# Two-layer encoder with latent, neighbourhood and gated differential attention

A Trainium2 kernel in Tile, and a series of changes to it. Each change is traced through the code, then its result is given.

The kernel runs two layers over 1024 tokens of width 1024: modulated normalization, input projections, three attention branches, a gate and an output projection. Activations and weights are split into an F32R high part and a remainder, and the projections add the cross terms in PSUM. The modulation columns that are not needed at the start are computed by `ada_late`, taken one at a time from the list `late` while other work runs. The differential heads run as a loop of 32 items in which scores, transposes, value products and the staging of the next head's forms are interleaved with gate work from `stream`. Tiles rotate through tagged slots, four PSUM tags share the eight banks, and dependency tracking on tile accesses orders the engines, with `chain` and `tc.issue_after` adding issue order.

## The inputs

The reference program's inputs, by name, type and shape:

~~~text
x: float32 [1, 1024, 1024]
c: float32 [1, 1024]
ada_w: float32 [2, 1024, 3072]
ada_b: float32 [2, 3072]
norm_g: float32 [2, 1024]
w_in: float32 [2, 1024, 3360]
q_lat_g: float32 [2, 256]
w_uq: float32 [2, 256, 576]
kv_lat_g: float32 [2, 128]
w_ukv: float32 [2, 128, 768]
mla_q_g: float32 [2, 96]
mla_k_g: float32 [2, 96]
na_q_g: float32 [2, 64]
na_k_g: float32 [2, 64]
na_rpb: float32 [2, 6, 15, 31]
diff_q_g: float32 [2, 32]
diff_k_g: float32 [2, 32]
lam_q1: float32 [2, 32]
lam_k1: float32 [2, 32]
lam_q2: float32 [2, 32]
lam_k2: float32 [2, 32]
subln_g: float32 [2, 64]
w_out: float32 [2, 1024, 1024]
~~~

## The kernel

This version passes the check below. Parts that the changes do not touch are left out, as marked.

~~~python
import math
from contextlib import ExitStack
from functools import partial
import numpy as np
import concourse.bass as bass
import concourse.tile as tile
from concourse import mybir
from concourse.masks import make_identity
from concourse._compat import with_exitstack
F32 = mybir.dt.float32
F32R = mybir.dt.float32r
AF = mybir.ActivationFunctionType
ALU = mybir.AluOpType
AX = mybir.AxisListType
S = 1024
D = 1024
NT = 8
EPS = 1e-6
NEG = -1.0e30
N_IN = 3360
C_LAT, C_NA, C_DIFF, C_GATE = 0, 416, 1568, 2336
MLA_H, NA_H, DIFF_H = 6, 6, 4
OPT = dict(
    T=2,
    hl=(1, 3, 5, 7, 9, 11, 13, 15),
    na=dict(lead=4, tlead=6, ahead=3, delay=0.0, step=0.0),
    late=((0, 8, 0, 12, 4), (0, 0, 0, 8, 0)),
    next=dict(banks="FOFOFOFO", lo=(0, 1, 2, 3)),
    norms=(((0, 2), "V"), ((2, 2), "G")), ropes=((0, 2), (2, 2)), nas=(4, 5), vafter=2,
    gate=dict(plan=(6,) * 8 + (3, 2, 3, 3) * 34, turn=(2, 3, 4, 6), stage=(1, 2, 3, 4), defer=1, ev="A"),
    mla=dict(order="nkqKQ", lat="V", p=3, lead=6, setup=0.0, ahead=2, delay=0.0, step=0.0, fstep=0.0, vlag=0.0),
    wo=dict(lead=13.0, step=1.4, dve=()),
)
NA_CHUNKS = [(0, 2), (0, 3), (1, 3), (2, 3), (3, 3), (4, 3), (5, 3), (6, 2)]
@with_exitstack
def hybrid_encoder_kernel(
    ctx: ExitStack,
    tc: tile.TileContext,
    x: bass.AP,
    c: bass.AP,
    ada_w: bass.AP,
    ada_b: bass.AP,
    norm_g: bass.AP,
    w_in: bass.AP,
    q_lat_g: bass.AP,
    w_uq: bass.AP,
    kv_lat_g: bass.AP,
    w_ukv: bass.AP,
    mla_q_g: bass.AP,
    mla_k_g: bass.AP,
    na_q_g: bass.AP,
# ... lines 52 to 65 left out
    depth: int = 2,
    taps: dict | None = None,
):
    nc = tc.nc
    V, A, G, PE = nc.vector, nc.scalar, nc.gpsimd, nc.tensor
    taps = taps or {}
    A.preload_act_table_set("natural_log_exp_and_others")
    cp = ctx.enter_context(tc.tile_pool(name="cp", bufs=1))
    bp = ctx.enter_context(tc.tile_pool(name="bp", bufs=1))
    ps_s = ctx.enter_context(tc.tile_pool(name="ps_s", bufs=2, space=bass.MemoryType.PSUM))
    ps_1 = ctx.enter_context(tc.tile_pool(name="ps_1", bufs=2, space=bass.MemoryType.PSUM))
    dp = ctx.enter_context(tc.tile_pool(name="dp", bufs=1, space=bass.MemoryType.DRAM))
    xmid = dp.tile([S, D], F32, name="xmid")
    nk_d = dp.tile([128, 8, 384], F32, name="nk_d")
    v_d = dp.tile([8, 128, 6, 128], F32, name="v_d")
    wq_d = dp.tile([128, 3072], F32, name="wq_d")
    rpb_pk = dp.tile([depth * NA_H * 15 + 3, 31], F32, name="rpb_pk")
    rpb_rep = dp.tile([depth * NA_H, 129 * 512], F32, name="rpb_rep")
    count = [0]
    def T(pool, tag, shape, dt=F32, bufs=1):
        count[0] += 1
        return pool.tile(shape, dt, tag=tag, name=f"{tag}_{count[0]}", bufs=bufs)
    class Ring:
        def __init__(self, views):
            self.views, self.i = views, 0
        def __call__(self):
            self.i += 1
            return self.views[(self.i - 1) % len(self.views)]
    def pbig(dt=F32):
        return T(bp, "Pb", [128, 4096], dt)
    def cut(t, *spans):
        return Ring([t[:, a:b] for a, b in spans])
    def rawtile(shape, dt=F32):
        return T(bp, "raw", shape, dt, bufs=2)
    def psS():
        return T(ps_s, "S", [128, 1024], F32, bufs=2)
    def psT():
        return T(ps_1, "T", [128, 512], F32, bufs=OPT["T"])
    def psF():
        return T(ps_1, "F", [128, 512], F32, bufs=1) if OPT["T"] < 3 else psT()
    def psO():
        return T(ps_1, "O", [128, 512], F32, bufs=1)
    def f(ap):
        return ap.bitcast(F32)
    def tap(name, ap):
        if name in taps:
            nc.sync.dma_start(taps[name], ap)
    def copy_act(o, i, scale=1.0):
        A.activation(o, i, AF.Copy, scale=scale)
    ident = T(cp, "ident", [128, 128])
# ... lines 116 to 126 left out
    def token_tiles(ap):
        return ap.rearrange("(r g c) d -> g r c d", g=8, c=8)
# ... lines 129 to 140 left out
    def new_hT():
        for th in range(2):
            if th == 0:
                hparts[0] = [(0, T(bp, "R0", [128, 8, 2, 512], F32R), 8)]
            else:
                hparts[1] = [(4 * i, T(bp, f"R1{i}", [128, 4, 2, 512], F32R), 4) for i in range(2)]
            hT[th] = [t[:, k] for _, t, n in hparts[th] for k in range(n)]
# ... lines 148 to 151 left out
    wraw = [rawtile([128, 1024]) for _ in range(2)] + [T(cp, "t4", [128, 1024]), stage[0][:, 2048:3328]]
    wraw = [t[:, 0:832].rearrange("p (k n) -> p k n", k=2) for t in wraw]
    stage = [stage[0][:, i * 1024:(i + 1) * 1024] for i in range(2)] + [stage[1][:, i * 1024:(i + 1) * 1024] for i in range(6)]
    araw = [T(bp, t, [128, 2, 8, 256]) for t in ("R11", "Pb")]
    araw = Ring([t[:, i] for t in araw for i in range(2)] + [t[:, 0:2].rearrange("p a (k n) -> p (a k) n", n=256) for t in n1] + [araw[1][:, 0]])
# ... lines 157 to 159 left out
    arow = aux[:, 512:1024]
    vT = [T(cp, f"vT{l}", [128, 48]) for l in range(depth)]
    mod = [T(cp, f"mod{l}", [128, 24]) for l in range(depth)]
    AT = [T(cp, f"AT{l}", [128, 8]) for l in range(depth)]
    def vec_a(l):
        vr = T(cp, "t2", [128, 640])[0:32, 0:128]
        nc.sync.dma_start(vr[0:24], ada_b[l].rearrange("(a b) -> a b", b=128))
        nc.sync.dma_start(vr[24:32], norm_g[l].rearrange("(a b) -> a b", b=128))
        pv = psT()
        PE.transpose(pv[:, 0:32], vr, ident[0:32, 0:32])
        V.tensor_copy(vT[l][:, 0:32], pv[:, 0:32])
    def vec_b(l):
        vr = T(cp, "t2", [128, 640])[0:8, 0:128]
# ... lines 173 to 179 left out
        for r0, src in ((5, na_q_g), (6, na_k_g), (7, subln_g)):
            for e in range(2):
                nc.sync.dma_start(vr[r0:r0 + 1, e * 64:(e + 1) * 64], src[l:l + 1])
        pv = psO()
        PE.transpose(pv[:, 0:8], vr, ident[0:8, 0:8])
        t = vT[l]
        V.tensor_copy(t[:, 32:40], pv[:, 0:8])
        V.tensor_mul(t[:, 40:41], t[:, 37:38], t[:, 38:39])
# ... lines 188 to 193 left out
    def ada_src(l, j0, nb):
        return ada_w[l].rearrange("(p k) n -> p k n", k=8)[:, :, j0 * 128:(j0 + nb) * 128]
    def ada_scale(l, j=slice(0, 8)):
        V.scalar_tensor_tensor(AT[l][:, j], mod[l][:, 8:16][:, j], 1.0, vT[l][:, 24:32][:, j], ALU.add, ALU.mult)
    def ada_load(i):
        raws = [araw() for _ in range(2)]
        for b in range(2):
            nc.sync.dma_start(raws[b], ada_src(0, 2 * i + 8 * b, 2))
        return raws
    def ada_first(i, raws):
        pm = psO()
        for b in range(2):
            for k in range(2):
                for g in range(4):
                    PE.matmul(pm[g * 32:g * 32 + 32, b * 256:(b + 1) * 256], ssp[:, g * 2 + k], raws[b][:, g * 2 + k],
                              start=(k == 0), stop=(k == 1), skip_group_check=True)
        copy_act(arow, pm)
        pm = psO()
        for j in range(4):
            PE.matmul(pm[:, j:j + 1], arow[:, j * 128:(j + 1) * 128], one, start=True, stop=True)
        for b in range(2):
            js = slice(2 * i + 8 * b, 2 * i + 8 * b + 2)
            V.tensor_tensor(mod[0][:, js], pm[:, 2 * b:2 * b + 2], vT[0][:, js], ALU.add)
        ada_scale(0, slice(2 * i, 2 * i + 2))
    def ada_late(l, j, raw):
        src = ada_src(l, j, 1)
        acc = T(cp, "acc", [128, 128], bufs=2)
        for k in range(8):
            if k % 4 == 0:
                nc.sync.dma_start(raw[:, k:k + 4], src[:, k:k + 4])
            if k == 0:
                V.tensor_scalar(acc, raw[:, 0], ssb[:, 0:1], None, ALU.mult)
            else:
                V.scalar_tensor_tensor(acc, raw[:, k], ssb[:, k:k + 1], acc, ALU.mult, ALU.add)
        pm = psO()
        PE.matmul(pm[:, 0:1], acc, one, start=True, stop=True)
        V.tensor_tensor(mod[l][:, j:j + 1], pm[:, 0:1], vT[l][:, j:j + 1], ALU.add)
    def rstd_newton(dst, ss, n, width):
        w = T(cp, "t2", [128, 640])
        v, y, t = w[:, 0:width], w[:, 128:128 + width], w[:, 256:256 + width]
        V.tensor_scalar(v, ss, 1.0 / n, EPS, ALU.mult, ALU.add)
        A.activation(y, v, AF.Ln)
        A.activation(y, y, AF.Exp, scale=-0.5)
        V.tensor_tensor(t, y, y, ALU.mult)
        V.tensor_tensor(t, t, v, ALU.mult)
        V.tensor_scalar(t, t, -0.5, 1.5, ALU.mult, ALU.add)
        V.tensor_tensor(dst, y, t, ALU.mult)
    def rms_scale(st):
        V.tensor_scalar(st[:, 1:2], st[:, 0:1], 1.0 / D, EPS, ALU.mult, ALU.add)
        A.activation(st[:, 2:3], st[:, 1:2], AF.Ln)
        A.activation(st[:, 2:3], st[:, 2:3], AF.Exp, scale=-0.5)
        V.scalar_tensor_tensor(st[:, 3:4], st[:, 2:3], st[:, 1:2], st[:, 2:3], ALU.mult, ALU.mult)
        V.tensor_scalar(st[:, 3:4], st[:, 3:4], -0.5, 1.5, ALU.mult, ALU.add)
        V.tensor_tensor(st[:, 4:5], st[:, 2:3], st[:, 3:4], ALU.mult)
    def norm_tile(l, tt, xt, xr, hbuf):
        h = hbuf.rearrange("p (k n) -> p k n", k=8)
        st = T(cp, "st", [128, 8], bufs=2)
        A.activation(h, xt.rearrange("p (k n) -> p k n", k=8), AF.Square, accum_out=st[:, 0:1])
        rms_scale(st)
        V.tensor_scalar(xr, xt, st[:, 4:5], None, ALU.mult)
        for k0 in (0, 4):
            ps = psT().rearrange("p (k n) -> p k n", k=4)
            for k in range(4):
                PE.transpose(ps[:, k], xr[:, (k0 + k) * 128:(k0 + k + 1) * 128], ident)
            for k in range(4):
                j = k0 + k
                A.activation(h[:, j], ps[:, k], AF.Identity, bias=mod[l][:, j:j + 1], scale=AT[l][:, j:j + 1])
        th, tq = tt // 4, tt % 4
        for k0, t, n in hparts[th]:
# ... lines 263 to 265 left out
            V.tensor_tensor(lo, h[:, k0:k0 + n], f(hi), ALU.subtract)
    def load_block(l, kp, c0, n, piece, raw=None, o=512, loaded=False, act=False, lo=()):
        raw = rawtile([128, 2, 512]) if raw is None else raw
        pieces = []
        if not loaded:
            nc.sync.dma_start(raw[:, :, 0:n], w_rows(l, kp, c0, n))
        for kk in range(2):
            p = piece()
            if act:
                copy_act(p[:, 0:n], raw[:, kk, 0:n])
            else:
                V.tensor_copy(p[:, 0:n], raw[:, kk, 0:n])
            (V if 2 * kp + kk in lo else G).tensor_tensor(p[:, o:o + n], raw[:, kk, 0:n], f(p[:, 0:n]), ALU.subtract)
            pieces.append((p[:, 0:n], p[:, o:o + n]))
        return pieces
    def load_chunk(l, c0, n, piece, raws=(None,) * 4, loaded=(), **kw):
        pieces = []
        for kp in range(4):
            pieces += load_block(l, kp, c0, n, piece, raws[kp], loaded=kp in loaded, **kw)
        return pieces
    def w_rows(l, kp, c0, n):
        return w_in[l, kp * 256:(kp + 1) * 256, c0:c0 + n].rearrange("(k p) n -> p k n", p=128)
    vec_a(0)
    w_sg = T(bp, "sg", [128, 8, 1024], F32R)
    w_ring = Ring([w_sg[:, i] for i in range(8)])
    w_first = [[None] * 8]
    def start_rms(tt):
        st = T(cp, "st", [128, 8], bufs=2)
        A.activation(psS(), x0[tt], AF.Square, accum_out=st[:, 0:1])
        rms_scale(st)
        V.tensor_scalar(x0[tt], x0[tt], st[:, 4:5], 0.0, ALU.mult, ALU.add)
    def start_turn(th, k):
        ps = psF() if k % 3 == 2 else psT()
        for t in range(4):
            PE.transpose(ps[:, t * 128:(t + 1) * 128], x0[th * 4 + t][:, k * 128:(k + 1) * 128], ident)
        copy_act(stage[k].rearrange("p (g r c) -> p g r c", g=8, c=8)[:, :, th * 8:th * 8 + 8],
                 ps.rearrange("p (r g c) -> p g r c", g=8, c=8))
    def start_mod(th, k):
        h = stage[k][:, th * 512:(th + 1) * 512]
        A.activation(hT[th][k][:, 0], h, AF.Identity, bias=mod[0][:, k:k + 1], scale=AT[0][:, k:k + 1])
        A.activation(h, h, AF.Identity, bias=mod[0][:, k:k + 1], scale=AT[0][:, k:k + 1])
        (G if (th * 8 + k) in OPT['hl'] else V).tensor_tensor(hT[th][k][:, 1], h, f(hT[th][k][:, 0]), ALU.subtract)
    def start_project(k, tts):
        w = w_first[0]
        for tt in tts:
            hi, lo = (hT[tt // 4][k][:, i, tt % 4 * 128:(tt % 4 + 1) * 128] for i in range(2))
            PE.matmul(banks[tt], hi, w[k][0], start=(k == 0), stop=False)
            PE.matmul(banks[tt], hi, w[k][1], start=False, stop=False)
            PE.matmul(banks[tt], lo, w[k][0], start=False, stop=(k == 7))
    for tt in range(8):
        nc.sync.dma_start(x0[tt], x_n[tt])
        start_rms(tt)
        if tt % 4 == 3:
            for k in range(8):
                start_turn(tt // 4, k)
    for i in range(4):
        raws = ada_load(i)
        w_first[0][2 * i:2 * i + 2] = load_block(0, i, C_LAT, 416, w_ring, wraw[i], act=True)
        ada_first(i, raws)
        if i == 0:
            new_hT()
            banks = [psS(), psS()]
            banks = [s[:, a:a + 416] for s in banks for a in (0, 512)] + [b()[:, 0:416] for b in (psT, psT, psF)]
        for k in (2 * i, 2 * i + 1):
            for th in (1, 0):
                start_mod(th, k)
            start_project(k, (4, 5, 6, 0, 1, 2, 3))
    vec_b(0)
    banks.append(psO()[:, 0:416])
    for k in range(8):
        start_project(k, (7,))
    ropet = T(cp, "rope", [128, 8, 32])
    for t in range(8):
        src = rope[:, t].rearrange("(r g c) n -> r c g n", r=2, c=8)
        for r in range(2):
            nc.scalar.dma_start(ropet[t * 16 + r * 8:t * 16 + r * 8 + 8], src[r])
    cmask = T(cp, "cmask", [128, 24])
    rmask = T(cp, "rmask", [128, 16])
    def na_masks():
        rm = T(cp, "t2", [128, 640])[:, 0:32]
        cm = lambda o, *ap: bass.AP(tensor=colmask.tensor, offset=colmask.offset + o, ap=[list(i) for i in ap])
        nc.sync.dma_start(cmask, cm(8 * 64, (0, 16), (64, 8), (1, 24)))
        for half in range(2):
            nc.sync.dma_start(rm[half * 64:(half + 1) * 64], cm(half * (48 * 64 + 32), (128, 8), (0, 8), (1, 32)))
        G.tensor_copy(rmask, rm.rearrange("p (j two) -> p j two", two=2)[:, :, 0])
    def rpb_pack():
        for i in range(depth):
            nc.scalar.dma_start(rpb_pk[i * NA_H * 15:(i + 1) * NA_H * 15], na_rpb[i, :, :, 48:79].rearrange("h a b -> (h a) b"))
        nc.scalar.dma_start(rpb_pk[depth * NA_H * 15:], na_rpb[0, 0, 0:3, 48:79])
    def rpb_copies(i):
        base, pk = rpb_rep[i], rpb_pk[i * 15:i * 15 + 1]
        for c, n, run in ((0, 7, 513), (7, 1, 536)):
            dst = bass.AP(tensor=base.tensor, offset=base.offset + 513 * c, ap=[[8 * 512 + 31, 16], [513, n], [1, run]])
            src = bass.AP(tensor=pk.tensor, offset=pk.offset, ap=[[0, 16], [0, n], [1, run]])
            nc.scalar.dma_start(dst, src)
    late = [(0, j) for j in range(16, 24)] + [(1, j) for j in range(24) if depth > 1]
    late_raw, evicted = [None], [None]
    def late_step(n=1):
        for _ in range(n):
            if late:
                if late_raw[0] is None:
                    late_raw[0] = Ring([T(cp, "t4", [128, 8, 128])])
                if evicted[0] is None:
                    ada_late(*late.pop(0), late_raw[0]())
                else:
                    with tc.issue_after(evicted[0].ins):
                        ada_late(*late.pop(0), late_raw[0]())
    for l in range(depth):
        lam_init = 0.8 - 0.6 * math.exp(-0.3 * l)
# ... lines 375 to 379 left out
        piece = Ring([Wsg[:, i] for i in range(8)] + [Wpb[:, i] for i in range(4)])
        piece.i = 8 * len(w_first)
        gpiece = Ring([Wpb[:, i] for i in range(4)])
        def proj_chunk(c0, n, evict, side=None, piece=piece, o=512, steps=8, banks=()):
            pieces = w_first.pop() if w_first else load_chunk(l, c0, n, piece, o=o)
            for tt in range(8):
                th, tq = tt // 4, tt % 4
                ps = (banks[tt] if tt < len(banks) else psT)()[:, 0:n]
                for k in range(8):
                    hi = hT[th][k][:, 0, tq * 128:(tq + 1) * 128]
                    lo = hT[th][k][:, 1, tq * 128:(tq + 1) * 128]
                    PE.matmul(ps, hi, pieces[k][0], start=(k == 0), stop=False)
                    PE.matmul(ps, hi, pieces[k][1], start=False, stop=False)
# ... lines 393 to 397 left out
        def sumsq(ps, n, dsts, there=False):
            sq = ps if there else T(cp, "t2", [128, 640])
            ins = A.activation(sq[:, 0:n], ps, AF.Square)
            for lo_, hi_, w, dst in dsts:
                V.tensor_reduce(dst, sq[:, lo_:hi_].rearrange("p (g w) -> p g w", w=w), AX.X, ALU.add)
            return ins
# ... lines 404 to 406 left out
        def ev_lat(tt, ps):
            evicted[0] = V.tensor_copy(nlat[:, tt], ps)
            sq = T(cp, "t2", [128, 640])
            for i, (a, b) in enumerate(((0, 256), (256, 384), (384, 416))):
                A.activation(sq[:, a:b], ps[:, a:b], AF.Square, accum_out=st_lat[:, i, tt:tt + 1])
# ... lines 412 to 431 left out
        for i, (a, b) in ((1, (256, 384)), (0, (0, 128)), (0, (128, 256))):
            src = nlat[:, :, a:b]
            G.tensor_tensor(src, src, rs_lat[:, i].unsqueeze(2).to_broadcast([128, 8, b - a]), ALU.mult)
        def rope_table(dst, gain, scale):
            cosb, sinb = ropet[:, :, 0:16], ropet[:, :, 16:32]
            for i, (tb, col, s) in enumerate(((cosb, 0, scale), (cosb, 16, scale), (sinb, 0, scale), (sinb, 16, -scale))):
                gcol = gain[:, col:col + 16].unsqueeze(1).to_broadcast([128, 8, 16])
                V.scalar_tensor_tensor(dst[:, :, i * 16:(i + 1) * 16], tb, s, gcol, ALU.mult, ALU.mult)
# ... lines 440 to 462 left out
        def latent_t(kc):
            pt = psS()
            for t in range(8):
                PE.transpose(pt[:, t * 128:(t + 1) * 128], nlat[:, t, kc * 128:(kc + 1) * 128], ident)
            return pt
# ... lines 468 to 484 left out
        def k_norm():
            V.tensor_tensor(st_k, st_k, st_lat[:, 2].unsqueeze(2).to_broadcast([128, 8, 6]), ALU.add)
            rstd_newton(rs_k.rearrange("p a b -> p (a b)"), st_k.rearrange("p a b -> p (a b)"), 96, 48)
            nc.sync.dma_start(nk_d, nk_t)
# ... lines 489 to 507 left out
        def ev_dv(tt, ps):
            copy_act(nd[:, tt, 512:768], ps)
# ... lines 510 to 514 left out
        def rope_src(side, h0, n):
            return nd[:, :, side * 256 + h0 * 64:side * 256 + (h0 + n) * 64].rearrange("p t (m d) -> p t m d", d=32)
# ... lines 517 to 533 left out
        def chain(fn):
            if chained[0] is None:
                ins = fn()
            else:
                with tc.issue_after(chained[0]):
                    ins = fn()
            chained[0] = ins.ins
        obox = {}
        events = []
        def at(key, *fns):
            for fn in fns:
                events.append((key, len(events), fn))
        def run_events():
            for _, _, fn in sorted(events, key=lambda e: e[:2]):
                fn()
            events.clear()
        def transpose_plain(src_cols, dst, n, act):
            pt = psT()
            for i in range(n):
# ... lines 553 to 559 left out
        def transpose_split(src_cols, hi4, lo4, n):
            pt = psT()
            for i in range(n):
                PE.transpose(pt[:, i * 128:(i + 1) * 128], src_cols(i), ident)
            pv = pt[:, 0:n * 128].rearrange("p (k n) -> p k n", n=128)
            copy_act(hi4, pv)
            V.tensor_tensor(lo4, pv, f(hi4), ALU.subtract)
# ... lines 567 to 586 left out
        def diff_form(h, i):
# ... lines 588 to 590 left out
            box = {}
            def stage():
                box["st"] = env["st"]()
                st = box["st"].rearrange("p (t a b d) -> p t a b d", t=8, a=2, b=2)
# ... lines 595 to 598 left out
                G.tensor_tensor(lo, s1, f(hi), ALU.subtract)
            def turn(th):
                if th == 0:
                    env["f"][h, side, m] = env["fr"]()
                ps = psT()
                def pe():
                    for t in range(4):
                        c = (th * 4 + t) * 128
                        ins = PE.transpose(ps.bitcast(F32R)[:, t * 128:(t + 1) * 128], box["st"][:, c:c + 128], identr)
                    return ins
                chain(pe)
                copy_act(env["f"][h, side, m][:, th * 512:(th + 1) * 512], ps)
                env["turned"] += th
            return stage, turn
        class DiffItem:
            def __init__(self, i):
                self.h, self.qt = i // 8, i % 8
                self.o = slice(64 * (i % 2), 64 * (i % 2) + 64)
                self.stt = T(cp, "sm", [128, 8], bufs=8)
            def scores(self, m):
                h, stt = self.h, self.stt
                q, k = env["f"][h, 0, m], env["f"][h, 1, m]
                ps = psS()
                def pe():
                    for a in range(2):
                        ins = PE.matmul(ps[:, a * 512:(a + 1) * 512], q[:, self.qt * 128:(self.qt + 1) * 128],
                                        k[:, a * 512:(a + 1) * 512], start=True, stop=True)
                    return ins
                chain(pe)
                V.tensor_reduce(stt[:, m:m + 1], ps, AX.X, ALU.max, negate=True)
                p = env["p1"][h] if m else env["p0"][h]()
                A.activation(p, ps.rearrange("p (k n) -> p k n", k=8), AF.Exp, bias=stt[:, m:m + 1],
                             accum_out=stt[:, 2 + m:3 + m])
                V.reciprocal(stt[:, 4 + m:5 + m], stt[:, 2 + m:3 + m])
                if m == 0:
                    G.tensor_scalar(p, p, stt[:, 4:5], 0.0, ALU.mult, ALU.add)
                    self.p = p
                else:
                    V.tensor_tensor(stt[:, 5:6], stt[:, 5:6], env["nlam"], ALU.mult)
                    V.scalar_tensor_tensor(self.p, p, stt[:, 5:6], self.p, ALU.mult, ALU.add)
            def turn(self):
                self.pt = env["pt"]()
                for kh in range(2):
                    ps = psT()
                    def pe():
                        for i in range(4):
                            ins = PE.transpose(ps[:, i * 128:(i + 1) * 128], self.p[:, kh * 4 + i], ident)
                        return ins
                    chain(pe)
                    copy_act(self.pt[:, kh * 4:kh * 4 + 4], ps.rearrange("p (k n) -> p k n", n=128))
        def diff_values(pair):
            v = nd[:, :, 512 + pair[0].h * 64:576 + pair[0].h * 64]
            qs = slice(pair[0].qt // 2 * 128, (pair[0].qt // 2 + 1) * 128)
            def pe():
                for k in range(8):
                    for it in pair:
                        ins = PE.matmul(env["O"][it.o, qs], v[:, k], it.pt[:, k], start=(k == 0), stop=(k == 7),
                                        skip_group_check=True)
                return ins
            chain(pe)
        def diff_norm(h):
            A.activation(env["tmp"][0], env["O"], AF.Square)
        def diff_norm2(h):
            y, O, e = env["tmp"][0], env["O"], h % 2
            own, other = slice(64 * e, 64 * e + 64), slice(64 - 64 * e, 128 - 64 * e)
            pss = psT()
            chain(lambda: PE.matmul(pss, blk, y, start=True, stop=True))
            A.activation(y, pss, AF.Ln, bias=epst, scale=1.0 / 64)
            A.activation(y, y, AF.Exp, scale=-0.5)
            V.tensor_tensor(y[own], O[own], y[own], ALU.mult)
            z = T(cp, "t2", [128, 640])[:, 0:512]
            V.tensor_tensor(z[own], O[other], y[other], ALU.mult)
            g = sg[own, 6 + h // 2].rearrange("p (t two n) -> p two t n", two=2, n=128)
            for half, w in ((e, y), (1 - e, z)):
                G.tensor_tensor(g[:, half], g[:, half], w[own].rearrange("p (t n) -> p t n", n=128), ALU.mult)
# ... lines 674 to 685 left out
        def gate_unit(j, th):
# ... lines 687 to 698 left out
            else:
                copy_act(g, ps)
            A.activation(w, g, AF.Exp, scale=-1.0)
            V.tensor_scalar(w, w, 1.0, 1.0e18, ALU.add, ALU.min)
            A.activation(w, w, AF.Ln)
            A.activation(w, w, AF.Exp, scale=-1.0)
            if j >= 6:
                V.scalar_tensor_tensor(g, g, vT[l][:, 42:43], w, ALU.mult, ALU.mult)
            else:
                G.tensor_tensor(g, g, w, ALU.mult)
            yield True
        def gate_stream(order):
            gate_weights(order[0])
            for i, j in enumerate(order):
                if i + 1 < len(order):
                    gate_weights(order[i + 1])
                else:
                    while env["turned"] < 4 * DIFF_H:
                        yield True
                    nq_weights()
                for th in range(2):
# ... lines 720 to 722 left out
        def gates(n):
            due[0] += n
            if due[1]:
                due[1] -= 1
                return
            while due[0] > 0:
                due[0] -= 1
                end = next(stream, stream)
                if end is stream or end:
                    due[1] = OPT["gate"]["defer"] - 1
                    return
        st_n = T(cp, "st_d", [128, 8, 16])[:, 0:6].rearrange("p a b -> p (a b)").rearrange("p (a b) -> p a b", b=12)
        rs_n = T(cp, "rs_d", [128, 8, 16])[:, 0:6].rearrange("p a b -> p (a b)").rearrange("p (a b) -> p a b", b=12)
        n1 = {}
        def nq_weights():
            n1["q"] = T(bp, "n1q", [128, 8, 384])
            raws = n1["q"].rearrange("p t n -> p (t n)").rearrange("p (i k n) -> p i k n", k=2, n=256)
            places = [t[:, i * 512:(i + 1) * 512] for t in env["st"].views for i in range(2)]
            places += [Wp[:, i * 512:(i + 1) * 512] for i in range(4)]
            n1["w"] = load_chunk(l, C_NA, 256, Ring(places), [raws[:, i] for i in range(4)], o=256)
        def nq_unit(tt):
            th, ts_ = tt // 4, slice(tt % 4 * 128, (tt % 4 + 1) * 128)
            ps = (psT if env["done"] else psF)()[:, 0:256]
            for k in range(8):
                for i, (a, b) in enumerate(((0, 0), (0, 1), (1, 0))):
                    chain(partial(PE.matmul, ps, hT[th][k][:, a, ts_], n1["w"][k][b], start=(k == 0 and i == 0),
                                  stop=(k == 7 and i == 2)))
                    if (k, i) != (7, 2):
                        yield
            V.tensor_copy(n1["q"][:, tt, 0:256], ps)
            sumsq(n1["q"][:, tt, 0:256], 256, [(0, 256, 64, st_n[:, tt, 0:4])])
            yield True
        env, due = diff_setup(), [0, 0]
        stream = gate_stream((6, 7, 0, 1, 2, 3, 4, 5))
        items = [DiffItem(i) for i in range(8 * DIFF_H)]
        forms_of = [[diff_form(h, i) for i in range(4)] for h in range(DIFF_H)]
        plan = list(OPT["gate"]["plan"])
        for i in range(4):
            stage, turn = forms_of[0][i]
            stage()
            gates(plan.pop(0))
            turn(0)
            gates(plan.pop(0))
            turn(1)
        n = len(items)
        for i in range(-1, n + 1):
            q, nxt = i % 8, forms_of[i // 8 + 1] if 0 <= i < 8 * DIFF_H - 8 else None
            if i + 1 < n:
                items[i + 1].scores(0)
            gates(plan.pop(0))
            if i + 1 < n:
                items[i + 1].scores(1)
            gates(plan.pop(0))
            if i > 1 and i % 2 == 0:
                diff_values(items[i - 2:i])
            gates(plan.pop(0))
            if nxt and q in OPT["gate"]["stage"]:
                nxt[OPT["gate"]["stage"].index(q)][0]()
            if 0 <= i < n:
                items[i].turn()
            gates(plan.pop(0))
            if nxt and q in OPT["gate"]["turn"]:
                for th in range(2):
                    nxt[OPT["gate"]["turn"].index(q)][1](th)
            if i > 0 and i % 8 == 0:
                diff_norm(i // 8 - 1)
            if i > 1 and i % 8 == 1:
                diff_norm2(i // 8 - 1)
        gates(16)
        diff_norm2(DIFF_H - 1)
        env["done"] = True
        while next(stream, stream) is not stream:
            pass
        tap(f"sg_{l}", sg)
        if l == 0:
            na_masks()
        Wnd = T(bp, "nd", [128, 6, 1024], F32R)
        nq, nk, nv = n1["q"], T(bp, "n1k", [128, 8, 384]), T(bp, "n1v", [128, 8, 384])
        def ev_nqk(tt, ps):
            evicted[0] = V.tensor_copy(nq[:, tt, 256:384], ps[:, 0:128])
            V.tensor_copy(nk[:, tt], ps[:, 128:512])
            sumsq(ps, 512, [(0, 512, 64, st_n[:, tt, 4:12])])
        def ev_nv(tt, ps):
            copy_act(nv[:, tt], ps)
        if late:
            late_raw[0] = Ring([T(cp, "t4", [128, 8, 128]), nl[:, 2048:3072].rearrange("p (k n) -> p k n", k=8)])
        wide = [Wnd[:, i] for i in range(6)] + [Wpb[:, 2 + i] for i in range(2)]
        proj_chunk(C_NA + 256, 512, ev_nqk, piece=Ring(wide), steps=OPT["late"][l][3])
        evicted[0] = None
        rstd_newton(rs_n.rearrange("p a b -> p (a b)"), st_n.rearrange("p a b -> p (a b)"), 64, 96)
# ... lines 813 to 827 left out
        def na_forms(h, part=(0, 1)):
            e = h % 2
            hs = slice(h * 64, (h + 1) * 64)
            m, o = (64, 0) if e else (0, 64)
            gq = vT[l][m:m + 64, 40:41]
            q, khi, klo = (forms[:, 3 * e + i] for i in range(3))
            ps_ = slice((h // 2) * 128, (h // 2 + 1) * 128)
            for th in range(2 if 0 in part else 0):
                ns = slice(th * 512, (th + 1) * 512)
                ps = psF()
                for t in range(4):
                    PE.transpose(ps[:, t * 128:(t + 1) * 128], nq[:, th * 4 + t, ps_], ident)
                A.activation(q[m:m + 64, ns], ps[m:m + 64], AF.Copy, scale=gq)
                V.scalar_tensor_tensor(q[o:o + 64, ns], ps[m:m + 64], gq, f(q[m:m + 64, ns]), ALU.mult, ALU.subtract)
            if 1 not in part:
# ... lines 843 to 848 left out
            for th in range(2):
                ns = slice(th * 512, (th + 1) * 512)
                ps = psF()
                for t in range(4):
                    PE.transpose(ps[:, t * 128:(t + 1) * 128], kn[:, th * 4 + t].rearrange("p h d -> p (h d)"), ident)
                copy_act(khi[:, ns], ps)
                V.tensor_tensor(klo[:, ns], ps, f(khi[:, ns]), ALU.subtract)
        def na_item(h, p):
# ... lines 857 to 861 left out
            def first():
                te, ti = na_tabs[h]
                ps = psS()[:, 0:w]
                ks = slice(c0 * 128, c0 * 128 + w)
                PE.matmul(ps, q[:, p * 128:(p + 1) * 128], khi[:, ks], start=True, stop=False)
# ... lines 867 to 878 left out
            def second():
                pb = box["p"]
                qs = slice(tq * 128, (tq + 1) * 128)
                transpose_plain(lambda i: pb[:, i * 128:(i + 1) * 128], PTf[qb][:, 0:n, qs], n, True)
            def third():
                if p == 1:
                    obox["na", h] = psO()
                O = obox["na", h][:, p // 2 * 128:(p // 2 + 1) * 128]
# ... lines 887 to 893 left out
            def finish():
                m = 64 * e
                g = sg[m:m + 64, 3 + h // 2].rearrange("p (t two n) -> p two t n", two=2, n=128)
                for half in range(2):
                    O = obox["na", h][half * 64:half * 64 + 64].rearrange("p (t n) -> p t n", n=128)
                    V.tensor_tensor(g[:, half], g[:, half], O, ALU.mult)
# ... lines 900 to 950 left out
        def mla_v(h):
            with ExitStack() as after:
                if h < 2:
                    after.enter_context(tc.issue_after(na_late[0].ins))
                nc.gpsimd.dma_start(mla[f"v{h % 2}"], v_d[:, :, h].rearrange("t p d -> p t d"))
# ... lines 956 to 992 left out
        def mla_kt(h, th):
# ... lines 994 to 997 left out
            hi, lo = (forms[:, (6, 4)[e] + i, th * 512:(th + 1) * 512] for i in range(2))
            copy_act(hi, ps)
            V.tensor_tensor(lo, ps, f(hi), ALU.subtract)
        def mla_item(h, qt):
# ... lines 1002 to 1006 left out
            def first():
                ps = psS()
                for a in range(2):
                    o, ks = ps[:, a * 512:(a + 1) * 512], slice(a * 512, (a + 1) * 512)
                    PE.matmul(o, qhi[:, ts_], khi[:, ks], start=True, stop=False)
                    PE.matmul(o, qhi[:, ts_], klo[:, ks], start=False, stop=False)
                    PE.matmul(o, qlo[:, ts_], khi[:, ks], start=False, stop=True)
                stt = T(cp, "sm", [128, 8], bufs=8)
                rs = mla["rs_q"][:, h, qt:qt + 1]
                V.tensor_reduce(stt[:, 0:1], ps, AX.X, ALU.max, negate=True)
                V.tensor_tensor(stt[:, 3:4], stt[:, 0:1], rs, ALU.mult)
                p = att_p()
                A.activation(p, ps, AF.Exp, bias=stt[:, 3:4], scale=rs, accum_out=stt[:, 1:2])
                V.reciprocal(stt[:, 2:3], stt[:, 1:2])
                mla["g"] = G.tensor_scalar(p, p, stt[:, 2:3], 0.0, ALU.mult, ALU.add)
                box["p"] = p
            def second():
# ... lines 1024 to 1027 left out
                PT = mla["PT"][b]
# ... lines 1029 to 1032 left out
            def pv(k):
                if k == 0:
                    box["o"] = psO()[:, 0:256]
                for hl in range(2):
                    PE.matmul(box["o"], mla[f"v{e}"][:, k], mla["PT"][b][:, hl, k], start=(k == 0 and hl == 0), stop=(k == 7 and hl == 1))
            def finish():
                O = box["o"]
                u = T(cp, "t2", [128, 640])[:, 0:256]
                m, o = (64, 0) if e else (0, 64)
                copy_act(u[m:m + 64], O[o:o + 64])
                V.tensor_tensor(u[m:m + 64], O[m:m + 64], u[m:m + 64], ALU.add)
                g = sg[m:m + 64, h // 2, (qt // 2) * 256:(qt // 2 + 1) * 256]
                (V if h == MLA_H - 1 and qt == 7 else G).tensor_tensor(g, g, u[m:m + 64], ALU.mult)
            return first, second, ([partial(pv, k) for k in range(8)] + [finish] if qt % 2 else [])
        wo = {}
        wo_t = {}
        def load_wo(i):
            if i == 0:
                t = T(bp, "n1v", [128, 3, 1024], F32R)
                wo_t["s"] = [t[:, j] for j in range(3)] + mla["free"]
                wo_t["x"] = mla["x"]
            if i == 5:
                t = T(bp, "nl", [128, 3, 1024], F32R)
                wo_t["s"] += [t[:, j] for j in range(3)] + [T(cp, "t4", [128, 1024], F32R)] + mla["free_v"]
            k, raw, (hi, lo) = (4, 5, 6, 7, 3, 0, 1, 2)[i], wo_t["x"][:, i % 2], wo_t["s"][2 * i:2 * i + 2]
            nc.sync.dma_start(raw, w_out[l, k * 128:(k + 1) * 128])
            V.tensor_copy(hi, raw)
            (V if i in OPT["wo"]["dve"] else G).tensor_tensor(lo, raw, f(hi), ALU.subtract)
            wo[k] = (hi, lo)
        def make_gb():
            gb = wo_t["x"][:, 2]
            dg = rawtile([128, 1024])
            ones, dg = dg[:, 0:128], dg[:, 128:1024].rearrange("p (a n) -> p a n", n=128)
            with tc.issue_after(mla["g"].ins):
                G.memset(ones, 1.0)
            for hf in range(2):
                ps = psF()
                for j in range(4):
                    d = dg[:, hf * 3 + j % 4]
                    G.tensor_scalar(d, ident, mod[l][:, 16 + hf * 4 + j:17 + hf * 4 + j], 0.0, ALU.mult, ALU.add)
                    PE.matmul(ps[:, j * 128:(j + 1) * 128], ones, d, start=True, stop=True)
                copy_act(gb[:, hf * 512:(hf + 1) * 512], ps)
        na_tabs, na_late = {}, [None]
        pos = 0
        def h_na(h, p, o):
            def table():
                na_tabs[h] = na_table(h)
            at(p - o["tlead"], table)
            if h:
                at(p - o["lead"], lambda: na_forms(h))
        def h_mla(h, p, o):
            if h == 0:
# ... lines 1085 to 1091 left out
        for kind, heads, make, hook in (("na", NA_H, na_item, h_na),
                                        ("mla", MLA_H, mla_item, h_mla)):
            o = OPT[kind]
            for h in range(heads):
                hook(h, pos, o)
                for qt in range(8):
                    first, second, third = make(h, qt)
                    start = pos - o["ahead"]
                    at(start, first)
                    at(pos + 0.5, second)
                    for i, fn in enumerate(third):
                        at(pos + 0.6 + o["delay"] + (i + 1) * o["step"], fn)
                    pos += 1
        for i in range(7):
            at(pos - OPT["wo"]["lead"] + i * OPT["wo"]["step"], partial(load_wo, i))
        at(pos - 4, make_gb)
        run_events()
        load_wo(7)
        tap(f"mix_{l}", sg)
        gb = wo_t["x"][:, 2]
        ring1 = cut(pbig(), (0, 1024), (1024, 2048), (2048, 3072), (3072, 4096))
        if l + 1 < depth:
            ada_scale(l + 1)
            new_hT()
            w_raw = [wo_t["x"][:, i].rearrange("p (k n) -> p k n", k=2) for i in range(2)] + [None] * 2
            for kp in range(2):
                nc.sync.dma_start(w_raw[kp][:, :, 0:416], w_rows(l + 1, kp, C_LAT, 416))
        for tt in range(8):
            xt = ring1()
            nc.sync.dma_start(xt, x_t[tt] if l == 0 else xm_t[tt])
            ps = psS()
            for half in (1, 0):
                mx = rawtile([128, 2, 4, 128], F32R)
                src = sg[:, half * 4:half * 4 + 4, tt * 128:(tt + 1) * 128]
                V.tensor_copy(mx[:, 0], src)
                G.tensor_tensor(mx[:, 1], src, f(mx[:, 0]), ALU.subtract)
                for k in (3, 0, 1, 2):
                    w = wo[half * 4 + k]
                    first, last = half == 1 and k == 3, half == 0 and k == 2
                    for n in range(2):
                        o, ns = ps[:, n * 512:(n + 1) * 512], slice(n * 512, (n + 1) * 512)
                        PE.matmul(o, mx[:, 0, k], w[0][:, ns], start=first, stop=False)
                        PE.matmul(o, mx[:, 0, k], w[1][:, ns], start=False, stop=False)
                        PE.matmul(o, mx[:, 1, k], w[0][:, ns], start=False, stop=last)
# ... lines 1136 to 1143 left out
        if l + 1 < depth:
            w_sg = T(bp, "sg", [128, 8, 1024], F32R)
            w_first = [load_chunk(l + 1, C_LAT, 416, Ring([w_sg[:, i] for i in range(8)]), w_raw, loaded=range(2), lo=OPT["next"]["lo"])]
_INS = ["x", "c", "ada_w", "ada_b", "norm_g", "w_in", "q_lat_g", "w_uq", "kv_lat_g", "w_ukv", "mla_q_g", "mla_k_g",
        "na_q_g", "na_k_g", "na_rpb", "diff_q_g", "diff_k_g", "lam_q1", "lam_k1", "lam_q2", "lam_k2", "subln_g",
# ... lines 1149 to 1171 left out
def kernel(**inputs):
# ... lines 1173 to 1176 left out
    for name, a in host_arrays(inputs).items():
        arrays[f"in_{name}_dram"] = a
        args.append(nc.dram_tensor(f"in_{name}_dram", a.shape, F32, kind="ExternalInput").ap())
    args.append(nc.dram_tensor("out_0_dram", (S, D), F32, kind="ExternalOutput").ap())
    with tile.TileContext(nc, schedule_with_timeline_sim=True) as tc:
        hybrid_encoder_kernel(tc, *args)
    r = _run(nc, [arrays], core_ids=[0])
    return r.results[0]["out_0_dram"][None]
~~~

## The check

Each version is built for the chip and then run in the instruction-level simulator with its race detector on. The run must end, and the outputs must be finite and agree with the reference within bounds. A version can fail by a data race (a PSUM bank conflict among them), a semaphore race, a deadlock, NaN or inf, wrong values, a read of memory that it has not written, or a refusal by the build. The simulator fills memory that was never written with NaN and refuses most reads of bytes that still belong to an earlier tile. Tile gives a tile its slot at its first write; tiles of one tag take their slots in the order in which the code first writes them, while other ready work may be reordered; a deadlock over slots is found when the kernel is built.

## Change 1, to the kernel above

~~~diff
--- before.py
+++ after.py
@@ -27,7 +27,7 @@
     late=((0, 8, 0, 12, 4), (0, 0, 0, 8, 0)),
     next=dict(banks="FOFOFOFO", lo=(0, 1, 2, 3)),
     norms=(((0, 2), "V"), ((2, 2), "G")), ropes=((0, 2), (2, 2)), nas=(4, 5), vafter=2,
-    gate=dict(plan=(6,) * 8 + (3, 2, 3, 3) * 34, turn=(2, 3, 4, 6), stage=(1, 2, 3, 4), defer=1, ev="A"),
+    gate=dict(plan=(6,) * 8 + (3, 2, 3, 3) * 34, turn=(2, 3, 4, 6), stage=(1, 2, 3, 5), defer=1, ev="A"),
     mla=dict(order="nkqKQ", lat="V", p=3, lead=6, setup=0.0, ahead=2, delay=0.0, step=0.0, fstep=0.0, vlag=0.0),
     wo=dict(lead=13.0, step=1.4, dve=()),
 )
@@ -225,9 +225,15 @@
                 V.tensor_scalar(acc, raw[:, 0], ssb[:, 0:1], None, ALU.mult)
             else:
                 V.scalar_tensor_tensor(acc, raw[:, k], ssb[:, k:k + 1], acc, ALU.mult, ALU.add)
-        pm = psO()
-        PE.matmul(pm[:, 0:1], acc, one, start=True, stop=True)
-        V.tensor_tensor(mod[l][:, j:j + 1], pm[:, 0:1], vT[l][:, j:j + 1], ALU.add)
+        late_end()
+        late_acc.append((l, j, acc))
+    late_acc = []
+    def late_end():
+        if late_acc:
+            l, j, acc = late_acc.pop()
+            pm = psO()
+            PE.matmul(pm[:, 0:1], acc, one, start=True, stop=True)
+            V.tensor_tensor(mod[l][:, j:j + 1], pm[:, 0:1], vT[l][:, j:j + 1], ALU.add)
     def rstd_newton(dst, ss, n, width):
         w = T(cp, "t2", [128, 640])
         v, y, t = w[:, 0:width], w[:, 128:128 + width], w[:, 256:256 + width]
@@ -291,7 +297,10 @@
     w_first = [[None] * 8]
     def start_rms(tt):
         st = T(cp, "st", [128, 8], bufs=2)
-        A.activation(psS(), x0[tt], AF.Square, accum_out=st[:, 0:1])
+        if tt % 2:
+            V.tensor_tensor_reduce(psS(), x0[tt], x0[tt], 1.0, 0.0, ALU.mult, ALU.add, st[:, 0:1])
+        else:
+            A.activation(psS(), x0[tt], AF.Square, accum_out=st[:, 0:1])
         rms_scale(st)
         V.tensor_scalar(x0[tt], x0[tt], st[:, 4:5], 0.0, ALU.mult, ALU.add)
     def start_turn(th, k):
@@ -302,8 +311,8 @@
                  ps.rearrange("p (r g c) -> p g r c", g=8, c=8))
     def start_mod(th, k):
         h = stage[k][:, th * 512:(th + 1) * 512]
-        A.activation(hT[th][k][:, 0], h, AF.Identity, bias=mod[0][:, k:k + 1], scale=AT[0][:, k:k + 1])
-        A.activation(h, h, AF.Identity, bias=mod[0][:, k:k + 1], scale=AT[0][:, k:k + 1])
+        V.tensor_scalar(h, h, AT[0][:, k:k + 1], mod[0][:, k:k + 1], ALU.mult, ALU.add)
+        copy_act(hT[th][k][:, 0], h)
         (G if (th * 8 + k) in OPT['hl'] else V).tensor_tensor(hT[th][k][:, 1], h, f(hT[th][k][:, 0]), ALU.subtract)
     def start_project(k, tts):
         w = w_first[0]
@@ -320,7 +329,7 @@
                 start_turn(tt // 4, k)
     for i in range(4):
         raws = ada_load(i)
-        w_first[0][2 * i:2 * i + 2] = load_block(0, i, C_LAT, 416, w_ring, wraw[i], act=True)
+        w_first[0][2 * i:2 * i + 2] = load_block(0, i, C_LAT, 416, w_ring, wraw[i])
         ada_first(i, raws)
         if i == 0:
             new_hT()
@@ -770,24 +779,24 @@
             if i + 1 < n:
                 items[i + 1].scores(0)
             gates(plan.pop(0))
+            if nxt and q in OPT["gate"]["stage"]:
+                nxt[OPT["gate"]["stage"].index(q)][0]()
+            if i > 1 and q == 1:
+                diff_norm2(i // 8 - 1)
             if i + 1 < n:
                 items[i + 1].scores(1)
             gates(plan.pop(0))
             if i > 1 and i % 2 == 0:
                 diff_values(items[i - 2:i])
+                if q == 0:
+                    diff_norm(i // 8 - 1)
             gates(plan.pop(0))
-            if nxt and q in OPT["gate"]["stage"]:
-                nxt[OPT["gate"]["stage"].index(q)][0]()
             if 0 <= i < n:
                 items[i].turn()
             gates(plan.pop(0))
             if nxt and q in OPT["gate"]["turn"]:
                 for th in range(2):
                     nxt[OPT["gate"]["turn"].index(q)][1](th)
-            if i > 0 and i % 8 == 0:
-                diff_norm(i // 8 - 1)
-            if i > 1 and i % 8 == 1:
-                diff_norm2(i // 8 - 1)
         gates(16)
         diff_norm2(DIFF_H - 1)
         env["done"] = True
@@ -1060,6 +1069,7 @@
             (V if i in OPT["wo"]["dve"] else G).tensor_tensor(lo, raw, f(hi), ALU.subtract)
             wo[k] = (hi, lo)
         def make_gb():
+            late_end()
             gb = wo_t["x"][:, 2]
             dg = rawtile([128, 1024])
             ones, dg = dg[:, 0:128], dg[:, 128:1024].rearrange("p (a n) -> p a n", n=128)
@@ -1111,6 +1121,7 @@
         gb = wo_t["x"][:, 2]
         ring1 = cut(pbig(), (0, 1024), (1024, 2048), (2048, 3072), (3072, 4096))
         if l + 1 < depth:
+            late_end()
             ada_scale(l + 1)
             new_hT()
             w_raw = [wo_t["x"][:, i].rearrange("p (k n) -> p k n", k=2) for i in range(2)] + [None] * 2
~~~

The change defers each `ada_late` matmul to `late_end`, moves start-phase work between ACT and DVE, and reorders stage, `diff_norm` and `diff_norm2` in the differential loop. Two things are to be checked: whether every column of `mod` held in `late_acc` is written before `ada_scale` or `make_gb` reads it, and whether `diff_norm` and `diff_norm2` read a head's complete `env["O"]` before the next head overwrites it.

`late` lists 32 columns: (0, 16) to (0, 23), then (1, 0) to (1, 23). Each `ada_late` calls `late_end()` before `late_acc.append((l, j, acc))`, so at most one column is pending, and its `acc` keeps one of the tag's two slots while the next fills the other. The counts in `OPT["late"]` sum to 24 for layer 0 and 8 for layer 1. In layer 0 the step for (1, 0) closes (0, 23), and the call in `make_gb` closes (1, 15) before `ada_scale(l + 1)` reads columns 8 to 15. In layer 1 that call closes (1, 23) before `G.tensor_scalar` reads column 23. Every reader finds its columns written.

Head h's last `diff_values` comes at i = 8h + 8, where q is 0, and `diff_norm(i // 8 - 1)` follows it. `diff_norm2` comes at i = 8h + 9, or after the loop for head 3. The next head first writes `env["O"]` at i = 8h + 10. Both readers get one complete head.

Verdict: it passes the check.

Result: the version passed the check.

## Change 2, on top of change 1

~~~diff
--- before.py
+++ after.py
@@ -27,7 +27,7 @@
     late=((0, 8, 0, 12, 4), (0, 0, 0, 8, 0)),
     next=dict(banks="FOFOFOFO", lo=(0, 1, 2, 3)),
     norms=(((0, 2), "V"), ((2, 2), "G")), ropes=((0, 2), (2, 2)), nas=(4, 5), vafter=2,
-    gate=dict(plan=(6,) * 8 + (3, 2, 3, 3) * 34, turn=(2, 3, 4, 6), stage=(1, 2, 3, 5), defer=1, ev="A"),
+    gate=dict(plan=(6,) * 8 + (3, 2, 3, 3) * 34, turn=(2, 3, 4, 6), stage=(1, 2, 3, 4), defer=1, ev="A"),
     mla=dict(order="nkqKQ", lat="V", p=3, lead=6, setup=0.0, ahead=2, delay=0.0, step=0.0, fstep=0.0, vlag=0.0),
     wo=dict(lead=13.0, step=1.4, dve=()),
 )
@@ -311,8 +311,8 @@
                  ps.rearrange("p (r g c) -> p g r c", g=8, c=8))
     def start_mod(th, k):
         h = stage[k][:, th * 512:(th + 1) * 512]
-        V.tensor_scalar(h, h, AT[0][:, k:k + 1], mod[0][:, k:k + 1], ALU.mult, ALU.add)
-        copy_act(hT[th][k][:, 0], h)
+        A.activation(hT[th][k][:, 0], h, AF.Identity, bias=mod[0][:, k:k + 1], scale=AT[0][:, k:k + 1])
+        A.activation(h, h, AF.Identity, bias=mod[0][:, k:k + 1], scale=AT[0][:, k:k + 1])
         (G if (th * 8 + k) in OPT['hl'] else V).tensor_tensor(hT[th][k][:, 1], h, f(hT[th][k][:, 0]), ALU.subtract)
     def start_project(k, tts):
         w = w_first[0]
@@ -329,7 +329,7 @@
                 start_turn(tt // 4, k)
     for i in range(4):
         raws = ada_load(i)
-        w_first[0][2 * i:2 * i + 2] = load_block(0, i, C_LAT, 416, w_ring, wraw[i])
+        w_first[0][2 * i:2 * i + 2] = load_block(0, i, C_LAT, 416, w_ring, wraw[i], act=True)
         ada_first(i, raws)
         if i == 0:
             new_hT()
@@ -779,24 +779,24 @@
             if i + 1 < n:
                 items[i + 1].scores(0)
             gates(plan.pop(0))
-            if nxt and q in OPT["gate"]["stage"]:
-                nxt[OPT["gate"]["stage"].index(q)][0]()
-            if i > 1 and q == 1:
-                diff_norm2(i // 8 - 1)
             if i + 1 < n:
                 items[i + 1].scores(1)
             gates(plan.pop(0))
             if i > 1 and i % 2 == 0:
                 diff_values(items[i - 2:i])
-                if q == 0:
-                    diff_norm(i // 8 - 1)
             gates(plan.pop(0))
+            if nxt and q in OPT["gate"]["stage"]:
+                nxt[OPT["gate"]["stage"].index(q)][0]()
             if 0 <= i < n:
                 items[i].turn()
             gates(plan.pop(0))
             if nxt and q in OPT["gate"]["turn"]:
                 for th in range(2):
                     nxt[OPT["gate"]["turn"].index(q)][1](th)
+            if i > 0 and i % 8 == 0:
+                diff_norm(i // 8 - 1)
+            if i > 1 and i % 8 == 1:
+                diff_norm2(i // 8 - 1)
         gates(16)
         diff_norm2(DIFF_H - 1)
         env["done"] = True
@@ -1069,7 +1069,6 @@
             (V if i in OPT["wo"]["dve"] else G).tensor_tensor(lo, raw, f(hi), ALU.subtract)
             wo[k] = (hi, lo)
         def make_gb():
-            late_end()
             gb = wo_t["x"][:, 2]
             dg = rawtile([128, 1024])
             ones, dg = dg[:, 0:128], dg[:, 128:1024].rearrange("p (a n) -> p a n", n=128)
@@ -1121,7 +1120,6 @@
         gb = wo_t["x"][:, 2]
         ring1 = cut(pbig(), (0, 1024), (1024, 2048), (2048, 3072), (3072, 4096))
         if l + 1 < depth:
-            late_end()
             ada_scale(l + 1)
             new_hT()
             w_raw = [wo_t["x"][:, i].rearrange("p (k n) -> p k n", k=2) for i in range(2)] + [None] * 2
~~~

The change restores the former `start_mod`, weight-copy engine and differential-loop order, and removes the `late_end()` calls from `make_gb` and from before `ada_scale(l + 1)`. Two things are to be checked: whether all of `mod[l + 1][:, 8:16]` is written when `ada_scale(l + 1)` reads it, and whether all of `mod[l][:, 16:24]` is written when `make_gb` reads it in each layer.

`ada_late` computes `acc` for its column, lets `late_end()` finish the previous one, and then appends its own to `late_acc`. A column's write into `mod` therefore waits for the next `ada_late`. `late` holds 8 columns of layer 0 and 24 of layer 1, and the counts `(0, 8, 0, 12, 4)` take 24 of them in layer 0, the last being (1, 15). With both explicit calls gone, `ada_scale(l + 1)` reads `mod[l + 1][:, 8:16]` while columns 8 to 14 are written and column 15 is still in `late_acc`. The step for (1, 16), which would write it, belongs to layer 1 and is traced later. The read meets unwritten memory.

In layer 0 `make_gb` is safe, because the step for (1, 0) wrote (0, 23). In layer 1 nothing follows (1, 23), and `make_gb` reads column 23 unwritten. That second fault comes later, because layer 1 starts from `AT[1]`, which the faulty `ada_scale` produces.

Verdict: it reads memory that it has not written, or goes out of bounds.

Result: the version read memory that it had not written, or went out of bounds.

~~~text
RuntimeError: Attempt to read data for sbuf tensor mod1_21_113 (id: 26) accessed memory that's partially uninitialized
~~~

## Change 3, on top of change 1

~~~diff
--- before.py
+++ after.py
@@ -311,8 +311,8 @@
                  ps.rearrange("p (r g c) -> p g r c", g=8, c=8))
     def start_mod(th, k):
         h = stage[k][:, th * 512:(th + 1) * 512]
-        V.tensor_scalar(h, h, AT[0][:, k:k + 1], mod[0][:, k:k + 1], ALU.mult, ALU.add)
-        copy_act(hT[th][k][:, 0], h)
+        A.activation(hT[th][k][:, 0], h, AF.Identity, bias=mod[0][:, k:k + 1], scale=AT[0][:, k:k + 1])
+        A.activation(h, h, AF.Identity, bias=mod[0][:, k:k + 1], scale=AT[0][:, k:k + 1])
         (G if (th * 8 + k) in OPT['hl'] else V).tensor_tensor(hT[th][k][:, 1], h, f(hT[th][k][:, 0]), ALU.subtract)
     def start_project(k, tts):
         w = w_first[0]
~~~

The change makes `start_mod` apply scale and bias in two ACT activations, one into `hT[th][k][:, 0]` and one in place on `h`, instead of a DVE operation and a copy. Two things are to be checked: whether the first activation reads `h` before the second overwrites it, and whether `hT[th][k][:, 1]` is the difference between the modulated `h` and its rounded high part.

Both activations are issued on ACT, whose queue the Trainium skill's PSUM page calls strict FIFO. The first reads `h` and writes `hT[th][k][:, 0]`; the second reads and writes the same 512 columns of `h`, and the write after read between them is tracked. Earlier, `start_turn` for both values of th has filled `stage[k]`, and `ada_first(i, raws)` has written columns 2 * i and 2 * i + 1 of `mod[0]` and `AT[0]`, which are the two values of k used in that trip. The first activation sees the unmodulated `h`.

The two instructions share input values, function, bias and scale, so they form the same result. The first stores it rounded in an F32R tile, and the second leaves it in `h`. The `ALU.subtract` on G or V reads `h` after the second and `hT[th][k][:, 0]` after the first, both tracked reads after writes. Each pair (th, k) occurs once, so `h` is modulated once, and `hT[th][k][:, 1]` is its remainder.

Verdict: it passes the check.

Result: the version passed the check.

## Change 4, on top of change 1

~~~diff
--- before.py
+++ after.py
@@ -27,7 +27,7 @@
     late=((0, 8, 0, 12, 4), (0, 0, 0, 8, 0)),
     next=dict(banks="FOFOFOFO", lo=(0, 1, 2, 3)),
     norms=(((0, 2), "V"), ((2, 2), "G")), ropes=((0, 2), (2, 2)), nas=(4, 5), vafter=2,
-    gate=dict(plan=(6,) * 8 + (3, 2, 3, 3) * 34, turn=(2, 3, 4, 6), stage=(1, 2, 3, 5), defer=1, ev="A"),
+    gate=dict(plan=(6,) * 8 + (3, 2, 3, 3) * 34, turn=(2, 3, 4, 6), stage=(1, 2, 3, 4), defer=1, ev="A"),
     mla=dict(order="nkqKQ", lat="V", p=3, lead=6, setup=0.0, ahead=2, delay=0.0, step=0.0, fstep=0.0, vlag=0.0),
     wo=dict(lead=13.0, step=1.4, dve=()),
 )
~~~

The change moves the staging of the fourth form of the next head from `q == 5` to `q == 4`, with its turn still at `q == 6`. Two things are to be checked: whether the `env["st"]` view that this stage writes has already been read by the turn of its earlier form, and whether `box["st"]` keeps the fourth form's data until both of its `turn` calls.

`nq_weights` cuts two places from each view of `env["st"]` and four from `Wp` for the eight pieces of `load_chunk`, so the ring has at least two views, and two is the tightest case. With two, the four forms of a head take them in turn: the first and third form one view, the second and fourth the other. At `q == 4` the fourth form is staged into the view of the second form, whose two `turn` calls closed the body at `q == 3`. The third form, turned at the end of `q == 4`, lies in the other view. The tracked write after read makes the stage wait for the second form's transposes, so its view has been read.

The next use of the fourth form's view is the second form of the following head, at `q == 2` of the next eight items. Both turns of the fourth form come at `q == 6`, before that. `nq_weights` also writes the views, but `while env["turned"] < 4 * DIFF_H:` holds it until all 16 forms are turned. `box["st"]` keeps its data.

Verdict: it passes the check.

Result: the version passed the check.

## Change 5, on top of change 1

~~~diff
--- before.py
+++ after.py
@@ -797,6 +797,10 @@
             if nxt and q in OPT["gate"]["turn"]:
                 for th in range(2):
                     nxt[OPT["gate"]["turn"].index(q)][1](th)
+            if i > 0 and i % 8 == 0:
+                diff_norm(i // 8 - 1)
+            if i > 1 and i % 8 == 1:
+                diff_norm2(i // 8 - 1)
         gates(16)
         diff_norm2(DIFF_H - 1)
         env["done"] = True
~~~

The change adds calls of `diff_norm` and `diff_norm2` at the end of the differential loop body, beside the calls already made earlier in that body. Two things are to be checked: whether `env["tmp"][0]` holds the square of `env["O"]` whenever `diff_norm2` begins, and whether each head's part of `sg` is multiplied by its normalized output exactly once.

At i = 8 `diff_norm(0)` runs twice over an unchanged `env["O"]`, so `env["tmp"][0]` holds the squares. At i = 9 the earlier `diff_norm2(0)` uses that buffer as `y` and overwrites it: the Exp leaves the reciprocal root, and `V.tensor_tensor(y[own], O[own], y[own], ALU.mult)` leaves signed normalized outputs in partitions 0 to 63. The added `diff_norm2(0)` at the end of i = 9 starts from that content, since the next `diff_norm` comes at i = 16. Its matmul with `blk` sums signed values over the head's 64 rows where squares belong. `A.activation(y, pss, AF.Ln, bias=epst, scale=1.0 / 64)` then takes the logarithm of a negative number wherever the sum divided by 64 plus `epst` is negative, which is NaN.

Both calls also end in `G.tensor_tensor(g[:, half], g[:, half], ...)`, so heads 0, 1 and 2 multiply their part of `sg` twice. That second fault is met later, because in the added call the Ln comes before the multiplication.

Verdict: it produces NaN or inf.

Result: the version produced NaN or inf.

~~~text
NonfiniteError: dt.float32@T_287_2436_set:[[512, 128], [1, 512]]_acted has 16256 nan elements, 24.8046875%
~~~

## Change 6, on top of change 3

~~~diff
--- before.py
+++ after.py
@@ -788,9 +788,9 @@
             gates(plan.pop(0))
             if i > 1 and i % 2 == 0:
                 diff_values(items[i - 2:i])
-                if q == 0:
-                    diff_norm(i // 8 - 1)
             gates(plan.pop(0))
+            if nxt and q in OPT["gate"]["stage"]:
+                nxt[OPT["gate"]["stage"].index(q)][0]()
             if 0 <= i < n:
                 items[i].turn()
             gates(plan.pop(0))
~~~

The change removes the `diff_norm` call after `diff_values` and adds a second stage call before `items[i].turn()`, keeping the one before `scores(1)`. Two things are to be checked: whether `env["tmp"][0]` holds the square of the finished head's `env["O"]` when `diff_norm2` reads it, and whether each form's `box["st"]` view still holds that form's data when `turn` transposes it.

The version it starts from calls `diff_norm` at one place, and the diff deletes that call, while `diff_norm2` stays at `q == 1` and after the loop. `A.activation(env["tmp"][0], env["O"], AF.Square)` is thus never issued. At i = 8 `diff_values(items[i - 2:i])` finishes head 0 in `env["O"]`. At i = 9 `diff_norm2(0)` sets `y` to `env["tmp"][0]`, and its `PE.matmul(pss, blk, y, start=True, stop=True)` reads columns that no square has filled. Their bytes still belong to earlier contents of the slot, and the simulator refuses the read; a chip would normalize by leftovers.

Each form of heads 1 to 3 is now staged twice, taking two views of `env["st"]`. The eight pieces of `nq_weights`, two per view and four from `Wp`, match a ring of two. At `q == 2` the second form fills both views before the first form's `turn` at the end of that trip, which then transposes the wrong form. That second fault only changes values for the final comparison, so the refused read ends the run first.

Verdict: it reads memory that it has not written, or goes out of bounds.

Result: the version read memory that it had not written, or went out of bounds.

~~~text
RuntimeError: Attempt to read data for sbuf tensor raw_183_1683 (id: 112) accessed memory that's potentially conflicting with
  - raw_112_878 (line 87, id: 74)
  - raw_160_1419 (line 87, id: 99)
~~~
